# Reworking the start of the first projection: adaptive-modulation weights prefetched into a separate buffer, the first channel modulated directly on TensorE, and input weights loaded and split in quarters

A Trainium2 kernel in raw Bass, reviewed for correctness before it was run.

## The reference

~~~python
import math
import jax, jax.numpy as jnp
from jax import lax
import numpy as np
D_MODEL = 1024
BATCH = 1
SEQ = 1024
DEPTH = 1
CHUNK = 64
EPS = 1e-6
SB_HEADS = 8
SB_HEAD_DIM = 64
SB_WIDTH = SB_HEADS * SB_HEAD_DIM
SB_BLOCK = 128
DN_HEADS = 4
DN_HEAD_DIM = 128
DN_WIDTH = DN_HEADS * DN_HEAD_DIM
CONV_WIDTH = 4
DN_CHUNK = CHUNK
ADA_SCALE = 0.3
IN_SIZES = [SB_WIDTH] * 4 + [DN_WIDTH] * 4 + [DN_HEADS] * 2 + [D_MODEL] * 2
IN_COLS = sum(IN_SIZES)
IN_SPLITS = [int(s) for s in np.cumsum(IN_SIZES)[:-1]]
kernel_name = "hybrid_stickbreak_gated_deltanet_block"
def rms_norm(x, g):
    xf = x.astype(jnp.float32)
    y = xf * lax.rsqrt(jnp.mean(xf * xf, axis=-1, keepdims=True) + EPS)
    return (y * g.astype(jnp.float32)).astype(x.dtype)
def l2_norm(x):
    xf = x.astype(jnp.float32)
    return xf * lax.rsqrt(jnp.sum(xf * xf, axis=-1, keepdims=True) + EPS)
def to_heads(t, n, d):
    b, s, _ = t.shape
    return t.reshape(b, s, n, d).transpose(0, 2, 1, 3)
def from_heads(t):
    b, h, s, d = t.shape
    return t.transpose(0, 2, 1, 3).reshape(b, s, h * d)
def stick_breaking_attention(q, k, v):
    S = q.shape[2]
    scale = 1.0 / math.sqrt(SB_HEAD_DIM)
    outs = []
    for start in range(0, S, SB_BLOCK):
        end = start + SB_BLOCK
        qb = q[:, :, start:end].astype(jnp.float32)
        kb = k[:, :, :end].astype(jnp.float32)
        vb = v[:, :, :end].astype(jnp.float32)
        z = jnp.einsum('bhqd,bhkd->bhqk', qb, kb) * scale
        q_pos = start + jnp.arange(SB_BLOCK)
        k_pos = jnp.arange(end)
        valid = k_pos[None, :] < q_pos[:, None]
        log_keep = jnp.where(valid, jax.nn.log_sigmoid(-z), 0.0)
        later = lax.cumsum(log_keep, axis=3, reverse=True) - log_keep
        w = jnp.where(valid, jnp.exp(jax.nn.log_sigmoid(z) + later), 0.0)
        outs.append(jnp.einsum('bhqk,bhkd->bhqd', w, vb))
    return jnp.concatenate(outs, axis=2).astype(v.dtype)
def causal_short_conv(x, w):
    K, C = w.shape
    out = lax.conv_general_dilated(x, w[:, None, :], window_strides=(1,), padding=[(K - 1, 0)],
                                   dimension_numbers=('NWC', 'WIO', 'NWC'), feature_group_count=C)
    return jax.nn.silu(out)
def gated_delta_rule(q, k, v, beta, g):
    B, H, S, Dk = q.shape
    Dv = v.shape[-1]
    C = DN_CHUNK
    N = S // C
    f32 = jnp.float32
    q = q.astype(f32) * (Dk ** -0.5)
    k, v, beta, g = k.astype(f32), v.astype(f32), beta.astype(f32), g.astype(f32)
    q, k, v = (t.reshape(B, H, N, C, t.shape[-1]) for t in (q, k, v))
    beta = beta.reshape(B, H, N, C)
    g = jnp.cumsum(g.reshape(B, H, N, C), axis=-1)
    tril = jnp.tril(jnp.ones((C, C), dtype=bool))
    strict = jnp.tril(jnp.ones((C, C), dtype=bool), -1)
    decay = jnp.exp(jnp.where(tril, g[..., :, None] - g[..., None, :], -jnp.inf))
    k_beta = k * beta[..., None]
    v_beta = v * beta[..., None]
    m = jnp.where(strict, jnp.einsum('bhnid,bhnjd->bhnij', k_beta, k) * decay, 0.0)
    u = lax.linalg.triangular_solve(m, v_beta, left_side=True, lower=True, unit_diagonal=True)
    w = lax.linalg.triangular_solve(m, k_beta * jnp.exp(g)[..., None], left_side=True,
                                    lower=True, unit_diagonal=True)
    intra = jnp.where(tril, jnp.einsum('bhnid,bhnjd->bhnij', q, k) * decay, 0.0)
    xs = tuple(jnp.moveaxis(t, 2, 0) for t in (q, k, u, w, g, intra))
    def step(state, inp):
        qc, kc, uc, wc, gc, ac = inp
        v_new = uc - jnp.einsum('bhcd,bhde->bhce', wc, state)
        o = (jnp.einsum('bhcd,bhde->bhce', qc * jnp.exp(gc)[..., None], state)
             + jnp.einsum('bhij,bhje->bhie', ac, v_new))
        g_last = gc[..., -1]
        state = (state * jnp.exp(g_last)[..., None, None]
                 + jnp.einsum('bhcd,bhce->bhde', kc * jnp.exp(g_last[..., None] - gc)[..., None], v_new))
        return state, o
    _, o = lax.scan(step, jnp.zeros((B, H, Dk, Dv), f32), xs)
    return jnp.moveaxis(o, 0, 2).reshape(B, H, S, Dv)
def hybrid_layer(x, c, ada_w, ada_b, norm_g, w_in, sb_q_g, sb_k_g, conv_w, dn_a_log,
                 dn_dt_bias, dn_norm_g, w_branch_sb, w_branch_dn, w_out):
    B, S, _ = x.shape
    mod = jax.nn.silu(c) @ ada_w + ada_b
    shift, scale, gate = jnp.split(mod, 3, axis=-1)
    h = rms_norm(x, norm_g) * (1.0 + scale[:, None]) + shift[:, None]
    p = h @ w_in
    (sb_q, sb_k, sb_v, sb_z, dn_q, dn_k, dn_v, dn_z, dn_b, dn_a,
     merge_sb, merge_dn) = jnp.split(p, IN_SPLITS, axis=-1)
    qa = rms_norm(to_heads(sb_q, SB_HEADS, SB_HEAD_DIM), sb_q_g)
    ka = rms_norm(to_heads(sb_k, SB_HEADS, SB_HEAD_DIM), sb_k_g)
    va = to_heads(sb_v, SB_HEADS, SB_HEAD_DIM)
    o_sb = from_heads(stick_breaking_attention(qa, ka, va)) * jax.nn.silu(sb_z)
    qkv = causal_short_conv(jnp.concatenate([dn_q, dn_k, dn_v], axis=-1), conv_w)
    qb, kb, vb = jnp.split(qkv, 3, axis=-1)
    qb = l2_norm(to_heads(qb, DN_HEADS, DN_HEAD_DIM))
    kb = l2_norm(to_heads(kb, DN_HEADS, DN_HEAD_DIM))
    vb = to_heads(vb, DN_HEADS, DN_HEAD_DIM)
    beta = jax.nn.sigmoid(dn_b.astype(jnp.float32)).transpose(0, 2, 1)
    log_decay = (-jnp.exp(dn_a_log.astype(jnp.float32))
                 * jax.nn.softplus(dn_a.astype(jnp.float32) + dn_dt_bias.astype(jnp.float32)))
    log_decay = log_decay.transpose(0, 2, 1)
    o_dn = gated_delta_rule(qb, kb, vb, beta, log_decay)
    o_dn = o_dn.transpose(0, 2, 1, 3)
    z_dn = dn_z.reshape(B, S, DN_HEADS, DN_HEAD_DIM).astype(jnp.float32)
    o_dn = (rms_norm(o_dn, dn_norm_g) * jax.nn.silu(z_dn)).reshape(B, S, DN_WIDTH).astype(x.dtype)
    y = (jax.nn.sigmoid(merge_sb) * (o_sb @ w_branch_sb)
         + jax.nn.sigmoid(merge_dn) * (o_dn @ w_branch_dn))
    out = y @ w_out
    return x + gate[:, None] * out
def setup_inputs(seed: int = 0) -> dict:
    key = jax.random.key(seed)
    ks = jax.random.split(key, 16)
    f32 = jnp.float32
    D = D_MODEL
    nrm = lambda k, shape, s: jax.random.normal(k, shape, f32) * s
    dt = jnp.exp(jax.random.uniform(ks[10], (DEPTH, DN_HEADS), f32, math.log(1e-3), math.log(1e-1)))
    return {
        "x": nrm(ks[0], (BATCH, SEQ, D), 1.0),
        "c": nrm(ks[1], (BATCH, D), 1.0),
        "ada_w": nrm(ks[2], (DEPTH, D, 3 * D), ADA_SCALE * D ** -0.5),
        "ada_b": nrm(ks[3], (DEPTH, 3 * D), 0.02),
        "norm_g": 1.0 + nrm(ks[4], (DEPTH, D), 0.02),
        "w_in": nrm(ks[5], (DEPTH, D, IN_COLS), D ** -0.5),
        "sb_q_g": 1.0 + nrm(ks[6], (DEPTH, SB_HEAD_DIM), 0.02),
        "sb_k_g": 1.0 + nrm(ks[7], (DEPTH, SB_HEAD_DIM), 0.02),
        "conv_w": nrm(ks[8], (DEPTH, CONV_WIDTH, 3 * DN_WIDTH), CONV_WIDTH ** -0.5),
        "dn_a_log": jnp.log(jax.random.uniform(ks[9], (DEPTH, DN_HEADS), f32, 1.0, 16.0)),
        "dn_dt_bias": dt + jnp.log(-jnp.expm1(-dt)),
        "dn_norm_g": 1.0 + nrm(ks[11], (DEPTH, DN_HEAD_DIM), 0.02),
        "w_branch_sb": nrm(ks[12], (DEPTH, SB_WIDTH, D), SB_WIDTH ** -0.5),
        "w_branch_dn": nrm(ks[13], (DEPTH, DN_WIDTH, D), DN_WIDTH ** -0.5),
        "w_out": nrm(ks[14], (DEPTH, D, D), D ** -0.5),
    }
def reference(x, c, ada_w, ada_b, norm_g, w_in, sb_q_g, sb_k_g, conv_w, dn_a_log,
              dn_dt_bias, dn_norm_g, w_branch_sb, w_branch_dn, w_out):
    for l in range(DEPTH):
        x = hybrid_layer(x, c, ada_w[l], ada_b[l], norm_g[l], w_in[l], sb_q_g[l], sb_k_g[l],
                         conv_w[l], dn_a_log[l], dn_dt_bias[l], dn_norm_g[l],
                         w_branch_sb[l], w_branch_dn[l], w_out[l])
    return x
_drawn_inputs = setup_inputs
def setup_inputs(seed=0):
    import zlib
    import numpy as np
    out = dict(_drawn_inputs(seed))
    spreads = {}
    factors = {'ada_b': 6.337,
     'norm_g': 8.0,
     'sb_q_g': 8.0,
     'sb_k_g': 8.0,
     'dn_a_log': 6.049,
     'dn_dt_bias': 2.745,
     'dn_norm_g': 8.0}
    for name, (base, spread) in spreads.items():
        noise = np.random.default_rng([zlib.crc32(name.encode()), seed]).standard_normal(out[name].shape)
        drawn = base * np.exp(spread * noise) if base else spread * noise
        out[name] = __import__('jax').numpy.asarray(drawn.astype(out[name].dtype))
    for name, factor in factors.items():
        out[name] = (out[name] * factor).astype(out[name].dtype)
    return out
~~~

## The kernel before

This version passed the check below.

Parts that the change does not touch are left out, as marked.

~~~python
from contextlib import ExitStack
import numpy as np
import concourse.bass as bass
from concourse import mybir
F32 = mybir.dt.float32
F32R = mybir.dt.float32r
ALU = mybir.AluOpType
ACT = mybir.ActivationFunctionType
X = mybir.AxisListType.X
P = 128
EPS = 1e-6
MASKED = -(2.0 ** 100)
EXP_MAX = 40.0
KB = 1024
def constants():
    a = np.arange(P)
    row, col = a[:, None], a[None, :]
    blocks = [
        row == col,
        np.ones((P, P)),
        row >= col,
        row < col,
# ... lines 23 to 28 left out
def hybrid_block(nc, x, c, ada_w, ada_b, norm_g, w_in, sb_q_g, sb_k_g, conv_w, dn_a_log, dn_dt_bias,
                 dn_norm_g, w_branch_sb, w_branch_dn, w_out, const, out, upto=99):
    _, S, D = x.shape
    ST, KT = S // P, D // P
    SBW, DNW = w_branch_sb.shape[1], w_branch_dn.shape[1]
    HD = sb_q_g.shape[1]
    SBH = SBW // HD
    DND = dn_norm_g.shape[1]
    DNH = DNW // DND
    TAPS = conv_w.shape[1]
    assert (S, D, HD, DND, TAPS) == (1024, 1024, 64, 128, 4) and SBW == DNW == 512
    PAIRS = SBH // 2
    CT = 3 * DNW // P
    ZT = SBW // P
    COL_SBZ = 3 * SBW
    COL_DN = 4 * SBW
    COL_DNZ = COL_DN + 3 * DNW
    COL_BA = COL_DNZ + DNW
    COL_MSB = COL_BA + 2 * DNH
    COL_MDN = COL_MSB + D
    ctx = ExitStack()
    with ctx:
        base = (nc.sbuf_base + 31) // 32 * 32
        size = (nc.sbuf_usable_end - base) // 32 * 32
        ctx.enter_context(nc.sbuf_tensor("arena", [P, size // 4], F32))
# ... lines 54 to 61 left out
        def sem(name):
            return ctx.enter_context(nc.semaphore(name))
        psum = ctx.enter_context(nc.psum_tensor("psum", [P, 8, 512], F32))
# ... lines 65 to 75 left out
        V_C, V_NG, V_AB, V_CW, V_DG = 0, KT, 2 * KT, 5 * KT, 5 * KT + TAPS * CT
# ... lines 77 to 82 left out
        REND = size
        WB = 2 * DNH
        r = Region(R0, REND)
        rows = r("rows", [P, 3, ST, SBW])
        over_rows = Region(R0, r.at)
        xrow = over_rows("xrow", [P, ST, D])
        ada = Region(R0 + 24 * KB, R0 + 48 * KB)("ada", [P, 3, KT, 2, P])
        w1raw = r("w1raw", [P, 2, KT, 256 + WB])
        w1 = r("w1", [P, 2, 2, KT, 256 + WB], F32R)
        w1hi, w1lo = w1[:, 0], w1[:, 1]
        over_h = Region(r.at, r.at + 16 * KB)
        w12 = over_h("w12", [P, 2, KT, 256], F32R)
        w1hi2, w1lo2 = w12[:, 0], w12[:, 1]
        hst = r("hst", [P, 2, S])
        macc = r("macc", [P, 2, 256])
        r.at = over_h.at
        adag = r("adag", [P, 2, KT, P])
        gacc = r("gacc", [P, D])
        sq1 = r("sq1", [P, 2, SBW])
        adab = r("adab", [33, D])
        params = r("params", [89, P])
        small = lambda name, n, dt=F32: r(name, [P, n], dt)
        ss0, y0, rstd0 = small("ss0", ST), small("y0", ST), small("rstd0", ST)
        nt0 = r("nt0", [P, 2, ST // 2])
        g1, shift, ab1 = small("g1", KT), small("shift", KT), small("ab1", KT)
        ec = r("ec", [P, 2, KT])
        gain = r("gain", [P, 3, HD])
        ss1, y1 = small("ss1", ST * SBH), small("y1", ST * SBH)
        nt1 = r("nt1", [P, 2, ST * SBH])
        rstd1 = r("rstd1", [P, ST, SBH])
        r = Region(R0 + 48 * KB, R0 + 96 * KB)
        qk = r("qk", [P, 2, 3, 2, S], F32R)
        vsh = [Region(R0 + (73 + 8 * i) * KB, R0 + (81 + 8 * i) * KB)(f"vsh{i}", [P, ST, 256]) for i in range(2)]
# ... lines 116 to 123 left out
        NC, NW = 4, 6
# ... lines 125 to 138 left out
        NB = ST * DNH
        zst = high("zst", [P, 2, 512])
        inv = low("inv", [P, NB, P])
        AT = low("AT", [P, ST] + W4[1:])
# ... lines 143 to 187 left out
        o_dram = nc.dram_tensor("o_scratch", (ZT, P, S), F32, kind="Internal").ap()
        v_dram = nc.dram_tensor("v_scratch", (1 + S, SBW), F32, kind="Internal").ap()
        m_dram = nc.dram_tensor("m_scratch", (P, NB, P), F32, kind="Internal").ap()
        i_dram = nc.dram_tensor("i_scratch", (2, P, 32, 32), F32, kind="Internal").ap()
        z_dram = nc.dram_tensor("z_scratch", (2 * ZT + 2 * KT, P, S), F32, kind="Internal").ap()
        phase_end = sem("phase_end")
        act_chain, dve_chain = sem("act_chain"), sem("dve_chain")
        chained = {}
        def link(eng, chain, ins):
            chained[chain.name] = chained.get(chain.name, 0) + 1
            ins.then_inc(chain, 1)
            eng.wait_ge(chain, chained[chain.name])
        def end_phase(eng, n):
            eng.drain().then_inc(phase_end, 1)
            eng.wait_ge(phase_end, 5 * n)
        def newton(dve, total, scale, eps, y, tmp, outp, factor=1.0):
            a, b = tmp
            link(dve, dve_chain, nc.vector.tensor_scalar(a, total, scale, eps, ALU.mult, ALU.add))
            link(dve, dve_chain, nc.vector.tensor_tensor(b, y, y, ALU.mult))
            link(dve, dve_chain, nc.vector.tensor_tensor(a, a, b, ALU.mult))
            link(dve, dve_chain, nc.vector.tensor_scalar(a, a, -0.5 * factor, 1.5 * factor, ALU.mult, ALU.add))
            return nc.vector.tensor_tensor(outp, y, a, ALU.mult)
        def three(out_, lh, ll, rh, rl, first, last):
            nc.tensor.matmul(out_, lh, rh, start=first, stop=False)
            nc.tensor.matmul(out_, lh, rl, start=False, stop=False)
            return nc.tensor.matmul(out_, ll, rh, start=False, stop=last)
        def cast(ap):
            return ap.bitcast(F32)
        par_in = sem("par_in")
        const_in = sem("const_in")
        x_in = [sem(f"x_in{i}") for i in range(ST // 2)]
        ada_in = [sem(f"ada_in{i}") for i in range(3)]
        par_t, par_ok = sem("par_t"), sem("par_ok")
        ec_ok = sem("ec_ok")
        y_ok, xn_ok, xt_mm = (sem(n) for n in ("y_ok", "xn_ok", "xt_mm"))
        mod_part, mod_mm, mod_ok, hf_ok = (sem(n) for n in ("mod_part", "mod_mm", "mod_ok", "hf_ok"))
        hlo_ok = sem("hlo_ok")
        w1_in = [sem(f"w1_in{i}") for i in range(2)]
        w1_hi, w1_lo, r_mm, r_ok = (sem(n) for n in ("w1_hi", "w1_lo", "r_mm", "r_ok"))
        par1_in = sem("par1_in")
        adag_in = [sem(f"adag_in{i}") for i in range(2)]
        gate_part, gacc_ok, gate_mm = sem("gate_part"), sem("gacc_ok"), sem("gate_mm")
        ss1_ok, y1_ok, n1_ok = sem("ss1_ok"), sem("y1_ok"), sem("n1_ok")
        join_ok = sem("join_ok")
        const_v = const.rearrange("p (n q) -> p n q", q=P)
        w_v = w_in[0].rearrange("(t p) n -> p t n", p=P)
        ada_v = ada_w[0].rearrange("(t p) n -> p t n", p=P)
        x_v = x[0].rearrange("(t p) d -> p t d", p=P)
        out_v = out[0].rearrange("(t p) d -> p t d", p=P)
        NCH = 3 * SBW // 256
        FIRST = ST - 1
        def ada_of(kt):
            return ada[:, (kt + 1) % 3]
        def have_ada(eng, kt):
            eng.wait_ge(ada_in[kt % 3], 32 * (kt // 3 + 1))
        def sp_0(sp):
            def load_x(i):
                sp.dma_start(xrow[:, 2 * i:2 * i + 2, :], x_v[:, 2 * i:2 * i + 2, :]).then_inc(x_in[i], 16)
            load_x(0)
            sp.dma_start(ident[:], const_v[:, 0]).then_inc(const_in, 16)
            sp.dma_start(ones[:], const_v[:, 1]).then_inc(const_in, 16)
            for row0, n, src in (
                (V_C, KT, c[0].rearrange("(t p) -> t p", p=P)),
                (V_NG, KT, norm_g[0].rearrange("(t p) -> t p", p=P)),
                (V_AB, 3 * KT, ada_b[0].rearrange("(t p) -> t p", p=P)),
                (V_CW, TAPS * CT, conv_w[0].rearrange("k (t p) -> (k t) p", p=P)),
                (V_DG, 1, dn_norm_g),
            ):
                sp.dma_start(params[row0:row0 + n, :], src).then_inc(par_in, 16)
            for i in range(1, ST // 2):
                load_x(i)
            def load_ada(kt):
                if kt == 2:
                    sp.wait_ge(xt_mm, 2 * KT)
                elif kt == 4:
                    sp.wait_ge(mod_mm, 2)
                elif kt >= 3:
                    sp.wait_ge(mod_part, max(kt - 3, 1))
                for part in range(2):
                    n0 = D * part + P * kt
                    sp.dma_start(ada_of(kt)[:, :, part], ada_v[:, :, n0:n0 + P]).then_inc(ada_in[kt % 3], 16)
            load_ada(0)
            for half in range(2):
                for ch in range(2):
                    kts = slice(KT // 2 * half, KT // 2 * (half + 1))
                    sp.dma_start(w1raw[:, ch, kts, 0:256], w_v[:, kts, 256 * ch:256 * ch + 256]).then_inc(w1_in[half], 16)
                if half == 0:
                    load_ada(1)
            for kt in range(2, KT):
                load_ada(kt)
            load_w1(sp, 2)
            load_w1(sp, 3)
        def load_w1(sp, ch):
            sp.wait_ge(w1_lo, max(ch - 1, 2))
            sp.dma_start(w1raw[:, ch % 2, :, 0:256], w_v[:, :, 256 * ch:256 * ch + 256]).then_inc(w1_in[ch % 2], 16)
            if ch == NCH - 1:
                sp.dma_start(w1raw[:, ch % 2, :, 256:256 + WB], w_v[:, :, COL_BA:COL_BA + WB]).then_inc(w1_in[ch % 2], 16)
        def turned(half, kt):
            return bank((KT * half + kt) % FIRST)
        def pe_0(pe):
            pe.wait_ge(const_in, 32)
            pe.wait_ge(par_in, 80)
            nc.tensor.transpose(bank(7)[:, 0:89], params[:, :], ident[0:89, 0:89]).then_inc(par_t, 1)
            pe.wait_ge(par_ok, 1)
            for half in range(2):
                for kt in range(KT):
                    for i in range(ST // 2):
                        st = ST // 2 * half + i
                        if kt == 0:
                            pe.wait_ge(xn_ok, st + 1)
                        if i == 0 and KT * half + kt >= FIRST:
                            pe.wait_ge(xt_ok, KT * half + kt - FIRST + 1)
                        t = nc.tensor.transpose(turned(half, kt)[:, P * i:P * i + P], xrow[:, st, P * kt:P * kt + P], ident[:, :])
                    t.then_inc(xt_mm, 1)
        SAME = 64
        def mod_cols(part, n=1):
            return bank(7)[:, SAME * part:SAME * part + n]
        def modulation(pe, kt):
            if kt:
                pe.wait_ge(mod_ok, kt)
            if kt == 1:
                have_ada(pe, kt)
                for part in range(2):
                    for k in range(KT):
                        t = nc.tensor.matmul(mod_cols(part, SAME), ada_of(kt)[:, k, part],
                                             silu_c[:, k:k + 1].to_broadcast([P, SAME]), start=k == 0, stop=k == KT - 1)
                t.then_inc(mod_mm, 1)
                return
            pe.wait_ge(mod_part, max(kt, 1))
            for part in range(2):
                t = nc.tensor.matmul(mod_cols(part), macc[:, kt % 2, P * part:P * part + P], ones[:, 0:1],
                                     start=True, stop=True)
            t.then_inc(mod_mm, 1)
        def act_0(act):
            act.preload_act_table_set("natural_log_exp_and_others")
            act.wait_ge(par_ok, 1)
            nc.scalar.activation(ec[:, 0], paramT[:, V_C:V_C + KT], ACT.Exp, scale=-1.0).then_inc(ec_ok, 1)
            def norm(half):
                a, b = ST // 2 * half, ST // 2 * (half + 1)
                for st in range(a, b):
                    act.wait_ge(x_in[st // 2], 16)
                    if st >= 2:
                        act.wait_ge(sqx_ok, st - 1)
                    nc.scalar.activation(adag[:, st % 2].rearrange("p a b -> p (a b)"), xrow[:, st, :], ACT.Square,
                                         accum_out=ss0[:, st:st + 1]).then_inc(sqx_ok, 1)
                act.wait_ge(sqx_ok, b)
                link(act, act_chain, nc.scalar.activation(y0[:, a:b], ss0[:, a:b], ACT.Ln, bias=eps_ap[:, 0:1],
                                                          scale=1.0 / D))
                nc.scalar.activation(y0[:, a:b], y0[:, a:b], ACT.Exp, scale=-0.5).then_inc(y_ok, 1)
            def keep_turned(half, kt):
                act.wait_ge(xt_mm, KT * half + kt + 1)
                nc.scalar.copy(hturn[:, kt, 512 * half:512 * half + 512], turned(half, kt)).then_inc(xt_ok, 1)
            def high_w():
                act.wait_ge(w1_in[0], 32)
                nc.scalar.copy(w1hi[:, :, 0:KT // 2, 0:256], w1raw[:, :, 0:KT // 2, 0:256]).then_inc(w1_hi, 1)
            def modulate(kt):
                act.wait_ge(mod_mm, kt + 1)
                nc.scalar.activation(shift[:, kt:kt + 1], mod_cols(0), ACT.Identity,
                                     bias=paramT[:, V_AB + kt:V_AB + kt + 1])
                nc.scalar.activation(g1[:, kt:kt + 1], mod_cols(1), ACT.Identity, bias=ab1[:, kt:kt + 1],
                                     scale=paramT[:, V_NG + kt:V_NG + kt + 1]).then_inc(mod_ok, 1)
                act.wait_ge(mod_ok, kt + 1)
                act.wait_ge(xt_ok, KT + kt + 1)
                if kt >= 2:
                    act.wait_ge(hlo_ok, kt - 1)
                for h in (hst[:, kt % 2], hhi[:, kt]):
                    t = nc.scalar.activation(h, hturn[:, kt], ACT.Identity, bias=shift[:, kt:kt + 1],
                                             scale=g1[:, kt:kt + 1])
                t.then_inc(hf_ok, 1)
            norm(0)
            norm(1)
            for kt in range(KT):
                keep_turned(0, kt)
            for kt in range(KT // 2):
                keep_turned(1, kt)
            high_w()
            modulate(0)
            for kt in range(KT // 2, KT):
                keep_turned(1, kt)
            for kt in range(1, KT):
                modulate(kt)
        sqx_ok, xt_ok = sem("sqx_ok"), sem("xt_ok")
        def scale_rows(dve, half):
            a, b = ST // 2 * half, ST // 2 * (half + 1)
            dve.wait_ge(y_ok, half + 1)
            link(dve, dve_chain, newton(dve, ss0[:, a:b], 1.0 / D, EPS, y0[:, a:b], (nt0[:, 0], nt0[:, 1]),
                                        rstd0[:, a:b]))
            for st in range(a, b):
                nc.vector.tensor_scalar(xrow[:, st, :], xrow[:, st, :], rstd0[:, st:st + 1], None,
                                        ALU.mult).then_inc(xn_ok, 1)
        def dve_0(dve):
            def channel_sums(kt):
                have_ada(dve, kt)
                if kt >= 2:
                    dve.wait_ge(mod_mm, kt - 1)
                weighted_sum(dve, macc[:, kt % 2].rearrange("p (a b) -> p a b", a=2), ada_of(kt), mod_part)
            def high_w():
                dve.wait_ge(w1_in[1], 32)
                nc.vector.tensor_copy(w1hi[:, :, KT // 2:KT, 0:256], w1raw[:, :, KT // 2:KT, 0:256]).then_inc(w1_hi, 1)
            def low_h(kt):
                dve.wait_ge(hf_ok, kt + 1)
                nc.vector.tensor_tensor(hlo[:, kt], hst[:, kt % 2], cast(hhi[:, kt]), ALU.subtract).then_inc(hlo_ok, 1)
            def low_w(half):
                dve.wait_ge(w1_hi, half + 1)
                kts = slice(KT // 2 * half, KT // 2 * (half + 1))
                nc.vector.tensor_tensor(w1lo[:, :, kts, 0:256], w1raw[:, :, kts, 0:256], cast(w1hi[:, :, kts, 0:256]),
                                        ALU.subtract).then_inc(w1_lo, 1)
            dve.wait_ge(const_in, 32)
            nc.vector.memset(eps_ap[:], EPS)
            nc.vector.memset(no_value, 0.0)
            nc.vector.tensor_copy(identr[:], ident[:])
            dve.wait_ge(par_t, 1)
            nc.vector.tensor_copy(paramT[:], bank(7)[:, 0:89]).then_inc(par_ok, 1)
            dve.wait_ge(ec_ok, 1)
            link(dve, dve_chain, nc.vector.tensor_scalar(ec[:, 0], ec[:, 0], 1.0, None, ALU.add))
            link(dve, dve_chain, nc.vector.reciprocal(ec[:, 1], ec[:, 0]))
            link(dve, dve_chain, nc.vector.tensor_tensor(silu_c[:], paramT[:, V_C:V_C + KT], ec[:, 1], ALU.mult))
            nc.vector.scalar_tensor_tensor(out=ab1[:], in0=paramT[:, V_AB + KT:V_AB + 2 * KT], scalar=1.0,
                                           in1=paramT[:, V_NG:V_NG + KT], op0=ALU.add, op1=ALU.mult)
            scale_rows(dve, 0)
            scale_rows(dve, 1)
            channel_sums(0)
            low_w(0)
            low_h(0)
            high_w()
            low_w(1)
            channel_sums(2)
            for kt in range(1, KT):
                low_h(kt)
                if kt + 2 < KT:
                    channel_sums(kt + 2)
        def weighted_sum(dve, acc, weights, done):
            link(dve, dve_chain, nc.vector.tensor_scalar(acc, weights[:, 0], silu_c[:, 0:1], None, ALU.mult))
            for kt in range(1, KT):
                t = nc.vector.scalar_tensor_tensor(out=acc, in0=weights[:, kt], scalar=silu_c[:, kt:kt + 1],
                                                   in1=acc, op0=ALU.mult, op1=ALU.add)
                if kt < KT - 1:
                    link(dve, dve_chain, t)
            t.then_inc(done, 1)
        def width_1(ch):
            return 256 + WB if ch == NCH - 1 else 256
        def high_of(ch):
            return w1hi2 if ch == 2 else w1hi[:, ch % 2 if ch < 2 else (ch + 1) % 2 if ch < NCH - 1 else 0]
        def low_of(ch):
            return w1lo2 if ch == 2 else w1lo[:, ch % 2 if ch < 2 else (ch + 1) % 2 if ch < NCH - 1 else 0]
# ... lines 433 to 439 left out
        def high_1(dve, ch):
            dve.wait_ge(w1_in[ch % 2], 32 + 16 * (ch // 2 + (ch == NCH - 1)))
            slot_free(dve, ch)
            n = width_1(ch)
            nc.vector.tensor_copy(high_of(ch)[:, :, 0:n], w1raw[:, ch % 2, :, 0:n]).then_inc(w1_hi, 1)
        def low_1(pool, ch):
            pool.wait_ge(w1_hi, ch + 1)
            slot_free(pool, ch)
            n = width_1(ch)
            nc.gpsimd.tensor_tensor(low_of(ch)[:, :, 0:n], w1raw[:, ch % 2, :, 0:n], cast(high_of(ch)[:, :, 0:n]),
                                    ALU.subtract).then_inc(w1_lo, 1)
        def low_2(dve):
            dve.wait_ge(w1_hi, 3)
            nc.vector.tensor_tensor(w1lo2, w1raw[:, 0, :, 0:256], cast(w1hi2), ALU.subtract).then_inc(w1_lo, 1)
        def pool_0(pool):
            pass
        GG = D // P
        no_value = adab[32:33, 0:SBW]
        vd_out = sem("a_vd_out")
        v_in = [sem(f"a_v_in{i}") for i in range(2)]
        def sp_1(sp):
            sp.dma_start(gain[:, 0], sb_q_g.to_broadcast([P, HD])).then_inc(par1_in, 16)
            sp.dma_start(gain[:, 1], sb_k_g.to_broadcast([P, HD])).then_inc(par1_in, 16)
            sp.dma_start(alog[:], dn_a_log.to_broadcast([P, DNH])).then_inc(par1_in, 16)
            sp.dma_start(dtb[:], dn_dt_bias.to_broadcast([P, DNH])).then_inc(par1_in, 16)
            for g in range(GG):
                if g == 0:
                    sp.wait_ge(sqx_ok, ST)
                if g >= 2:
                    sp.wait_ge(gate_part, g - 1)
                sp.dma_start(adag[:, g % 2], ada_v[:, :, 2 * D + P * g:2 * D + P * g + P]).then_inc(adag_in[g % 2], 16)
                if g in (3, 7):
                    load_w1(sp, 4 + g // 7)
            sp.wait_ge(par1_in, 64)
            sp.dma_start(adab[0:1, :], ada_b[:, 2 * D:3 * D]).then_inc(par1_in, 16)
            sp.wait_ge(w1_lo, NCH)
            sp.dma_start(v_dram[0:1], no_value).then_inc(vd_out, 16)
            sp.wait_ge(r_mm, (NCH - 2) * ST)
            load_w3(sp, 0)
# ... lines 479 to 482 left out
        def half_v(i):
            return slice(256 * i, 256 * i + 256)
        def store_v(sp, i):
            sp.dma_start(v_dram[1:1 + S, half_v(i)].rearrange("(t p) n -> p t n", p=P), rows[:, 2, :, half_v(i)]
                         ).then_inc(vd_out, 16)
        def load_shifted(sp, i):
            sp.dma_start(vsh[i][:], v_dram[0:S, half_v(i)].rearrange("(t p) n -> p t n", p=P)).then_inc(v_in[i], 16)
        def first_chunks(pe):
            def tile(st, kt):
                w = [t[:, 0:2, kt, 0:256] for t in (w1hi, w1lo)]
                return three(bank(st), hhi[:, kt, P * st:P * st + P], hlo[:, kt, P * st:P * st + P], w[0], w[1],
                             kt == 0, kt == KT - 1)
            modulation(pe, 0)
            for kt in range(KT):
                if kt != 1 and kt + 1 < KT:
                    modulation(pe, kt + 1)
                pe.wait_ge(w1_hi, 1 + (kt >= KT // 2))
                pe.wait_ge(w1_lo, 1 + (kt >= KT // 2))
                pe.wait_ge(hf_ok, kt + 1)
                pe.wait_ge(hlo_ok, kt + 1)
                for i in range(FIRST):
                    st = (i + 2) % FIRST
                    if kt == 0:
                        pe.wait_ge(xt_ok, min(KT + 2 + i, 2 * KT))
                    t = tile(st, kt)
                    if kt == 1 and i == 2:
                        modulation(pe, 2)
                    if kt == KT - 1:
                        t.then_inc(r_mm, 1)
            pe.wait_ge(mod_ok, KT)
            for kt in range(KT):
                t = tile(FIRST, kt)
            t.then_inc(r_mm, 1)
        def gate_rows(pe):
            pe.wait_ge(r_ok, ST)
            pe.wait_ge(gacc_ok, 1)
# ... lines 519 to 521 left out
        def pe_1(pe):
            first_chunks(pe)
            for ch in range(2, NCH):
                if ch == NCH - 1:
                    gate_rows(pe)
                pe.wait_ge(w1_hi, ch + 1)
                pe.wait_ge(w1_lo, ch + 1)
                for st in range(ST):
                    n = (ch - 1) * ST + st
                    pe.wait_ge(r_ok, n - 2 if ch == 2 and st < 4 else n - 3)
                    for kt in range(KT):
                        h_hi, h_lo = (h[:, kt, P * st:P * st + P] for h in (hhi, hlo))
# ... lines 534 to 542 left out
        def act_1(act):
            for st in range(ST):
                act.wait_ge(r_mm, st + 1)
                t = (st + 2) % FIRST if st < FIRST else st
                nc.scalar.copy(rows[:, 0, t, :], bank(t)).then_inc(r_ok, 1)
            for n in range(ST, (NCH - 1) * ST):
                ch, st = n // ST + 1, n % ST
# ... lines 550 to 553 left out
                if ch == NCH - 1:
                    nc.scalar.copy(ba[:, st, :], bank(n % 4)[:, 256:256 + WB])
                    act.wait_ge(join_ok, n - 2 * ST + 1)
                    nc.scalar.copy(rows[:, 2, st, 256:512], bank(n % 4)[:, 0:256]).then_inc(r_ok, 1)
                else:
                    if ch == 4:
                        act.wait_ge(join_ok, n - 2 * ST + 1)
                    nc.scalar.copy(rows[:, 1 if ch == 2 else 2, st], bank(n % 4)).then_inc(r_ok, 1)
                if n in (2 * ST + 7, 4 * ST + 1):
                    act.wait_ge(ss1_ok, 1 if n < 4 * ST else 2)
                    link(act, act_chain, nc.scalar.activation(y1[:], ss1[:], ACT.Ln, bias=eps_ap[:, 0:1], scale=1.0 / HD))
                    nc.scalar.activation(y1[:], y1[:], ACT.Exp, scale=-0.5).then_inc(y1_ok, 1)
                    if n >= 4 * ST:
                        act.preload_act_table_set("sigmoid_and_others")
# ... lines 568 to 630 left out
        NF = 2 * ZT + 2 * KT
# ... lines 632 to 646 left out
        def used(eng, i):
# ... lines 648 to 651 left out
            else:
                eng.wait_ge(br_mm, 2 * (i - T6) + 2)
        def weights(i):
            return tuple(w3x) if i == 1 else (w3hi[:, i % 2], w3lo[:, i % 2])
        def load_w3(sp, i):
# ... lines 657 to 660 left out
        def split_hi(dve, i):
            dve.wait_ge(w3_in, loaded[i])
            if i >= 2:
                used(dve, i - 2)
            nc.vector.tensor_copy(weights(i)[0], w3raw[:]).then_inc(w3_hi, 1)
        def split_lo(pool, i):
            pool.wait_ge(w3_hi, i + 1)
            if i >= 2:
                used(pool, i - 2)
            hi, lo = weights(i)
            nc.gpsimd.tensor_tensor(lo, w3raw[:], cast(hi), ALU.subtract).then_inc(w3_lo, 1)
        def have_w3(pe, i):
            pe.wait_ge(w3_hi, i + 1)
# ... lines 674 to 684 left out
        PRE, MID, HOP, SOLVE, BACK, LEVEL, SCAN, TAIL = 3, 6, 32, 36, 40, 12, 11, 8
        AT_MID = PRE * ST
        AT_HOP = AT_MID + MID * ST
        AT_SOLVE = AT_HOP + HOP
        AT_BACK = AT_SOLVE + SOLVE
        AT_LEVEL = AT_BACK + BACK
        AT_SCAN = AT_LEVEL + LEVEL
        AT_TAIL = AT_SCAN + SCAN * ST
        BEFORE = 16
        PIECES = 2 * KT
        NPIECES = NF * PIECES
        AFTER = (F2 * PIECES + BEFORE + AT_TAIL + TAIL) // KT
# ... lines 697 to 716 left out
        FILL_BANK = 6
# ... lines 718 to 730 left out
        def copy_fill_2(act, step):
            done = sum(k for at, k in fill_at.items() if at <= step)
            if fill_at.get(step, 0) and done % KT == 0:
                m = done // KT - 1
                act.wait_ge(z_mm4, m + 1)
                if m >= 1:
                    act.wait_ge(z_out[(m - 1) % 2], 16 * ((m + 1) // 2))
                nc.scalar.copy(zst2, bank(FILL_BANK).rearrange("p (a b) -> p a b", b=P)).then_inc(zc_ok, 1)
                store_z(act, m, zst2)
        def copy_z(act, n):
            if n % KT == KT - 1:
                act.wait_ge(z_mm4, n // KT + 1)
                if n // KT >= 2:
                    act.wait_ge(z_out[n // KT % 2], 16 * (n // KT // 2))
                nc.scalar.copy(zst[:, n // KT % 2], fill_bank(n // KT)).then_inc(zc_ok, 1)
                store_z(act, n // KT, zst[:, n // KT % 2].rearrange("p (a b) -> p a b", b=P))
            if n % PIECES == 11 and fill_tile(n) + 2 <= T6:
# ... lines 748 to 755 left out
        NST = len(steps)
        PER = 2 * ST
# ... lines 758 to 774 left out
        TURNS = ((1, 0), (1, 1), (0, 1), (0, 0))
# ... lines 776 to 903 left out
        def act_2(act):
# ... lines 905 to 912 left out
            def keep(n):
                act.wait_ge(z_mm, n + 1)
                if n >= NC:
                    act.wait_ge(t_mm, first_tile[n - NC + 1])
                nc.scalar.activation(stick[:, n % NC, 0:keys(n)], z_cols(n), ACT.Sigmoid, scale=-1.0).then_inc(keep_ok, 1)
            def copy_w(n, a):
                t = tile_of[n, a]
# ... lines 920 to 922 left out
                w = min(512, keys(n) - 512 * a)
                nc.scalar.copy(wT_slots[t % NW][:, 0:w // P], t_cols(n, a).rearrange("p (a b) -> p a b", b=P)).then_inc(w_ok, 1)
            def copy_out(m):
                pair, qb, _ = steps[2 * m]
# ... lines 927 to 952 left out
        def dve_2(dve):
# ... lines 954 to 961 left out
            def scan(n):
                dve.wait_ge(keep_ok, n + 1)
                p_ = stick[:, n % NC, 0:keys(n)][:, ::-1]
                nc.vector.tensor_tensor_scan(p_, p_, floor[:, S - keys(n):S][:, ::-1], 1.0, ALU.mult,
                                             ALU.max).then_inc(scan_ok, 1)
            for u in range(4):
                low(u)
# ... lines 969 to 981 left out
        def pool_2(pool):
# ... lines 983 to 986 left out
            for pair in range(PAIRS):
# ... lines 988 to 990 left out
                nc.gpsimd.tensor_tensor(v, vsh[pair // 2][:, :, P * (pair % 2):P * (pair % 2) + P], v,
                                        ALU.subtract).then_inc(dv_ok, 1)
            pool.wait_ge(dv_ok, PAIRS)
            nc.gpsimd.memset(cast(qk[HD:P, 1, 2]), 0.0).then_inc(c2_ok, 1)
# ... lines 995 to 1009 left out
        def decays_in(dve):
# ... lines 1011 to 1014 left out
            ch(nc.vector.tensor_tensor(t1, a_in, dtb[:, None, :].to_broadcast([P, ST, DNH]), ALU.add))
            nc.vector.tensor_scalar(ldec[:], t1, EXP_MAX, None, ALU.min).then_inc(pre_a, 1)
            dve.wait_ge(pre_b, 1)
            ch(nc.vector.tensor_tensor(t1, t1, ldec[:], ALU.max))
# ... lines 1019 to 1056 left out
        def dve_3(dve):
# ... lines 1058 to 1060 left out
            for i in range(CT):
# ... lines 1062 to 1069 left out
                tap = [paramT[:, V_CW + CT * k + i:V_CW + CT * k + i + 1] for k in range(TAPS)]
                nc.vector.tensor_scalar(acc, xpad[:, i % 2, 0:S], tap[0], None, ALU.mult).then_inc(tap_ok, 1)
                for k in range(1, TAPS):
                    dve.wait_ge(tap_ok, 1 + TAPS * i + k)
# ... lines 1074 to 1309 left out
        def act_4(act):
# ... lines 1311 to 1322 left out
            def rsqrt():
                act.wait_ge(g["sq"], ST)
                link(act, act_chain, nc.scalar.activation(y4[:], ss4[:], ACT.Ln, bias=eps_ap[:, 0:1]))
                nc.scalar.activation(y4[:], y4[:], ACT.Exp, scale=-0.5).then_inc(g["y"], 1)
            def decay_exp(r):
                act.wait_ge(g["D"], r + 1)
                nc.scalar.activation(flat(AT[:, r]), bank(5), ACT.Exp).then_inc(g["dec"], 1)
            def copy_below_32(q):
                act.wait_ge(g["T32"], q + 1)
# ... lines 1332 to 1335 left out
            def copy_turn_64(e):
                act.wait_ge(g["X64"], e + 1)
                if e >= 1:
                    act.wait_ge(g["T64"], e)
                nc.scalar.copy(X64[:].rearrange("p n i -> p (n i)"), bank(4)[0:64]).then_inc(g["x64"], 1)
            def copy_below_64(e):
                act.wait_ge(g["T64"], e + 1)
                if e >= 1:
                    act.wait_ge(g["Y64"], e)
                nc.scalar.copy(T64[64:P].rearrange("p n i -> p (n i)"), bank(5)[64:P]).then_inc(g["c64"], 1)
            def copy_keys(r):
                act.wait_ge(g["ktr"], r + 1)
                if r >= 2:
                    act.wait_ge(g["SU"], r - 1)
                nc.scalar.copy(flat(kr[:, r % 2]), bank(5)).then_inc(g["kc"], 1)
            def scaled_queries(r):
                act.wait_ge(g["QS"], r + 1)
# ... lines 1353 to 1366 left out
            def rsqrt_out():
                act.wait_ge(g["oy"], 1)
                link(act, act_chain, nc.scalar.activation(yo[:], sso[:], ACT.Ln, bias=eps_ap[:, 0:1], scale=1.0 / DND))
                nc.scalar.activation(yo[:], yo[:], ACT.Exp, scale=-0.5).then_inc(g["oy"], 1)
            def copy_out_t(r):
                act.wait_ge(g["OT"], r + 1)
                nc.scalar.copy(dnT[:, 0:DNH, P * r:P * r + P], by_head(bank(r % 2))).then_inc(g["aOT"], 1)
            act.preload_act_table_set("natural_log_exp_and_others")
            z(-BEFORE, 0)
            act.wait_ge(g["cum"], 1)
            nc.scalar.activation(dec4[:].rearrange("p a s h -> p (a s h)"), bank(7)[:, 0:3 * NB], ACT.Exp).then_inc(g["e4"], 1)
            for r in range(ST):
                squares(r)
# ... lines 1380 to 1579 left out
        def load_gating(sp, step):
# ... lines 1581 to 1592 left out
            if ZT <= step < ZT + 2:
                kts = slice(KT // 2 * (step - ZT), KT // 2 * (step - ZT + 1))
                sp.dma_start(w7raw[0][:, kts], wout_v[:, kts, 0:512]).then_inc(w7_in[0], 16)
        def act_5(act):
            def silu_z(i):
                act.wait_ge(z_in[i % ZT], 32 if i < ZT else 48)
                nc.scalar.activation(zraw[:, i, :], zraw[:, i, :], ACT.Silu).then_inc(zs_silu, 1)
            def high_part(i):
                act.wait_ge(g_ok, i + 1)
                nc.scalar.copy(ohi[:, i, :], zraw[:, i, :]).then_inc(ohi_ok, 1)
            def gate_act(i):
                silu_z(i)
# ... lines 1605 to 1608 left out
        def dve_5(dve):
# ... lines 1610 to 1617 left out
            def low_part(i):
                dve.wait_ge(ohi_ok, i + 1)
                nc.vector.tensor_tensor(olo[:, i, :], zraw[:, i, :], cast(ohi[:, i, :]), ALU.subtract).then_inc(olo_ok, 1)
            def gate_dve(i):
                gated(i)
# ... lines 1623 to 1632 left out
        X_ROWS = 16
# ... lines 1634 to 1686 left out
        def pool_6(pool):
            def low(n):
                pool.wait_ge(y_hi, n + 1)
                nc.gpsimd.tensor_tensor(hlo[:, n // 2, rows_of(n % 2)], sg[:, n // 2 % 2, 0, rows_of(n % 2)],
                                        cast(hhi[:, n // 2, rows_of(n % 2)]), ALU.subtract).then_inc(y_lo, 1)
            for n in range(2 * KT):
                i, half = n // 2, n % 2
# ... lines 1694 to 1701 left out
        def split_w7(dve, n):
            half, kts = n // 2, slice(KT // 2 * (n % 2), KT // 2 * (n % 2 + 1))
            dve.wait_ge(w7_in[half], 32)
            raw = w7raw[half][:, kts]
            nc.vector.tensor_copy(w7hi[half][:, kts], raw).then_inc(w7_hi, 1)
            dve.wait_ge(w7_hi, n + 1)
            nc.vector.tensor_tensor(w7lo[half][:, kts], raw, cast(w7hi[half][:, kts]), ALU.subtract).then_inc(w7_lo, 1)
        def sp_7(sp):
            sp.wait_ge(br_mm, 2 * KT)
            for n in range(2 * ST + 4):
# ... lines 1712 to 1715 left out
                if n in (1, 2):
                    kts = slice(KT // 2 * (n - 1), KT // 2 * n)
                    sp.dma_start(w7raw[1][:, kts], wout_v[:, kts, 512:1024]).then_inc(w7_in[1], 16)
                m = n - 4
                if m >= 0:
# ... lines 1721 to 1787 left out
INPUTS = ["x", "c", "ada_w", "ada_b", "norm_g", "w_in", "sb_q_g", "sb_k_g", "conv_w", "dn_a_log", "dn_dt_bias",
          "dn_norm_g", "w_branch_sb", "w_branch_dn", "w_out"]
def kernel(**inputs):
# ... lines 1791 to 1795 left out
    args = [nc.dram_tensor(n, a.shape, mybir.dt.from_np(a.dtype), kind="ExternalInput").ap()
            for n, a in arrays.items()]
    out = nc.dram_tensor("out", inputs["x"].shape, F32, kind="ExternalOutput").ap()
# ... lines 1799 to 1801 left out
~~~

## The change

The change shortens the path to the first projection matmuls. Modulation weights for every third channel tile move to a buffer over `adag`, so they no longer wait for `xrow` to be transposed, and channel tile 0 is reduced directly on TensorE between the two transpose halves. The first two weight chunks are split in quarters (`load_tiles`, `high_w(q)`, `low_w(q)`), so the matmuls for `kt` 0 and 1 can start once two row tiles are ready. ScalarE takes over the first product of the channel sums for `kt` 3 to 7 (`first_sum`) and all the high-part copies of the first two weight chunks, which unloads VectorE.

~~~diff
--- before.py
+++ after.py
@@ -95,8 +95,9 @@
         w1hi2, w1lo2 = w12[:, 0], w12[:, 1]
         hst = r("hst", [P, 2, S])
         macc = r("macc", [P, 2, 256])
         r.at = over_h.at
+        ada_2 = Region(r.at, r.at + 8 * KB)("ada_2", [P, KT, 2, P])
         adag = r("adag", [P, 2, KT, P])
         gacc = r("gacc", [P, D])
         sq1 = r("sq1", [P, 2, SBW])
         adab = r("adab", [33, D])
@@ -219,9 +220,10 @@
         ada_in = [sem(f"ada_in{i}") for i in range(3)]
         par_t, par_ok = sem("par_t"), sem("par_ok")
         ec_ok = sem("ec_ok")
         y_ok, xn_ok, xt_mm = (sem(n) for n in ("y_ok", "xn_ok", "xt_mm"))
-        mod_part, mod_mm, mod_ok, hf_ok = (sem(n) for n in ("mod_part", "mod_mm", "mod_ok", "hf_ok"))
+        mod_first, mod_part, mod_mm, mod_ok, hf_ok = (sem(n) for n in ("mod_first", "mod_part", "mod_mm", "mod_ok", "hf_ok"))
+        w1q_hi, w1q_lo = sem("w1q_hi"), sem("w1q_lo")
         hlo_ok = sem("hlo_ok")
         w1_in = [sem(f"w1_in{i}") for i in range(2)]
         w1_hi, w1_lo, r_mm, r_ok = (sem(n) for n in ("w1_hi", "w1_lo", "r_mm", "r_ok"))
         par1_in = sem("par1_in")
@@ -236,9 +238,9 @@
         out_v = out[0].rearrange("(t p) d -> p t d", p=P)
         NCH = 3 * SBW // 256
         FIRST = ST - 1
         def ada_of(kt):
-            return ada[:, (kt + 1) % 3]
+            return ada_2[:] if kt % 3 == 2 else ada[:, (kt + 1) % 3]
         def have_ada(eng, kt):
             eng.wait_ge(ada_in[kt % 3], 32 * (kt // 3 + 1))
         def sp_0(sp):
             def load_x(i):
@@ -256,25 +258,26 @@
                 sp.dma_start(params[row0:row0 + n, :], src).then_inc(par_in, 16)
             for i in range(1, ST // 2):
                 load_x(i)
             def load_ada(kt):
-                if kt == 2:
-                    sp.wait_ge(xt_mm, 2 * KT)
-                elif kt == 4:
-                    sp.wait_ge(mod_mm, 2)
-                elif kt >= 3:
-                    sp.wait_ge(mod_part, max(kt - 3, 1))
+                if kt == 3:
+                    sp.wait_ge(mod_mm, 1)
+                elif kt >= 4:
+                    sp.wait_ge(mod_part, kt - 3)
                 for part in range(2):
                     n0 = D * part + P * kt
                     sp.dma_start(ada_of(kt)[:, :, part], ada_v[:, :, n0:n0 + P]).then_inc(ada_in[kt % 3], 16)
+            def load_tiles(a, b, done):
+                for ch in range(2):
+                    sp.dma_start(w1raw[:, ch, a:b, 0:256], w_v[:, a:b, 256 * ch:256 * ch + 256]).then_inc(done, 16)
             load_ada(0)
-            for half in range(2):
-                for ch in range(2):
-                    kts = slice(KT // 2 * half, KT // 2 * (half + 1))
-                    sp.dma_start(w1raw[:, ch, kts, 0:256], w_v[:, kts, 256 * ch:256 * ch + 256]).then_inc(w1_in[half], 16)
-                if half == 0:
-                    load_ada(1)
-            for kt in range(2, KT):
+            load_tiles(0, 2, const_in)
+            load_ada(1)
+            load_ada(2)
+            load_tiles(2, 4, w1_in[0])
+            load_ada(3)
+            load_tiles(4, KT, w1_in[1])
+            for kt in range(4, KT):
                 load_ada(kt)
             load_w1(sp, 2)
             load_w1(sp, 3)
         def load_w1(sp, ch):
@@ -289,8 +292,10 @@
             pe.wait_ge(par_in, 80)
             nc.tensor.transpose(bank(7)[:, 0:89], params[:, :], ident[0:89, 0:89]).then_inc(par_t, 1)
             pe.wait_ge(par_ok, 1)
             for half in range(2):
+                if half:
+                    modulation(pe, 0)
                 for kt in range(KT):
                     for i in range(ST // 2):
                         st = ST // 2 * half + i
                         if kt == 0:
@@ -304,43 +309,52 @@
             return bank(7)[:, SAME * part:SAME * part + n]
         def modulation(pe, kt):
             if kt:
                 pe.wait_ge(mod_ok, kt)
-            if kt == 1:
+            if kt == 0:
+                pe.wait_ge(ec_ok, 2)
                 have_ada(pe, kt)
                 for part in range(2):
                     for k in range(KT):
                         t = nc.tensor.matmul(mod_cols(part, SAME), ada_of(kt)[:, k, part],
                                              silu_c[:, k:k + 1].to_broadcast([P, SAME]), start=k == 0, stop=k == KT - 1)
                 t.then_inc(mod_mm, 1)
                 return
-            pe.wait_ge(mod_part, max(kt, 1))
+            pe.wait_ge(mod_part, kt)
             for part in range(2):
                 t = nc.tensor.matmul(mod_cols(part), macc[:, kt % 2, P * part:P * part + P], ones[:, 0:1],
                                      start=True, stop=True)
             t.then_inc(mod_mm, 1)
         def act_0(act):
             act.preload_act_table_set("natural_log_exp_and_others")
-            act.wait_ge(par_ok, 1)
-            nc.scalar.activation(ec[:, 0], paramT[:, V_C:V_C + KT], ACT.Exp, scale=-1.0).then_inc(ec_ok, 1)
             def norm(half):
                 a, b = ST // 2 * half, ST // 2 * (half + 1)
                 for st in range(a, b):
                     act.wait_ge(x_in[st // 2], 16)
                     if st >= 2:
                         act.wait_ge(sqx_ok, st - 1)
-                    nc.scalar.activation(adag[:, st % 2].rearrange("p a b -> p (a b)"), xrow[:, st, :], ACT.Square,
+                    nc.scalar.activation(hst[:, st % 2], xrow[:, st, :], ACT.Square,
                                          accum_out=ss0[:, st:st + 1]).then_inc(sqx_ok, 1)
+                    if st == 1:
+                        act.wait_ge(par_ok, 1)
+                        nc.scalar.activation(ec[:, 0], paramT[:, V_C:V_C + KT], ACT.Exp, scale=-1.0).then_inc(ec_ok, 1)
                 act.wait_ge(sqx_ok, b)
                 link(act, act_chain, nc.scalar.activation(y0[:, a:b], ss0[:, a:b], ACT.Ln, bias=eps_ap[:, 0:1],
                                                           scale=1.0 / D))
                 nc.scalar.activation(y0[:, a:b], y0[:, a:b], ACT.Exp, scale=-0.5).then_inc(y_ok, 1)
             def keep_turned(half, kt):
                 act.wait_ge(xt_mm, KT * half + kt + 1)
                 nc.scalar.copy(hturn[:, kt, 512 * half:512 * half + 512], turned(half, kt)).then_inc(xt_ok, 1)
-            def high_w():
-                act.wait_ge(w1_in[0], 32)
-                nc.scalar.copy(w1hi[:, :, 0:KT // 2, 0:256], w1raw[:, :, 0:KT // 2, 0:256]).then_inc(w1_hi, 1)
+            def high_w(q):
+                act.wait_ge((const_in, w1_in[0], w1_in[1], w1_in[1])[q], 32 if q else 64)
+                kts = slice(2 * q, 2 * q + 2)
+                nc.scalar.copy(w1hi[:, :, kts, 0:256], w1raw[:, :, kts, 0:256]).then_inc(w1q_hi if q < 2 else w1_hi, 1)
+            def first_sum(kt):
+                act.wait_ge(ec_ok, 2)
+                have_ada(act, kt)
+                act.wait_ge(mod_mm, kt - 1)
+                nc.scalar.activation(macc[:, kt % 2].rearrange("p (a b) -> p a b", a=2), ada_of(kt)[:, 0], ACT.Copy,
+                                     scale=silu_c[:, 0:1]).then_inc(mod_first, 1)
             def modulate(kt):
                 act.wait_ge(mod_mm, kt + 1)
                 nc.scalar.activation(shift[:, kt:kt + 1], mod_cols(0), ACT.Identity,
                                      bias=paramT[:, V_AB + kt:V_AB + kt + 1])
@@ -357,16 +371,19 @@
             norm(0)
             norm(1)
             for kt in range(KT):
                 keep_turned(0, kt)
-            for kt in range(KT // 2):
-                keep_turned(1, kt)
-            high_w()
+            high_w(0)
+            keep_turned(1, 0)
             modulate(0)
-            for kt in range(KT // 2, KT):
+            for kt in range(1, KT):
                 keep_turned(1, kt)
             for kt in range(1, KT):
                 modulate(kt)
+                if kt + 2 < KT:
+                    first_sum(kt + 2)
+                if kt < 4:
+                    high_w(kt)
         sqx_ok, xt_ok = sem("sqx_ok"), sem("xt_ok")
         def scale_rows(dve, half):
             a, b = ST // 2 * half, ST // 2 * (half + 1)
             dve.wait_ge(y_ok, half + 1)
@@ -377,48 +394,45 @@
                                         ALU.mult).then_inc(xn_ok, 1)
         def dve_0(dve):
             def channel_sums(kt):
                 have_ada(dve, kt)
-                if kt >= 2:
-                    dve.wait_ge(mod_mm, kt - 1)
-                weighted_sum(dve, macc[:, kt % 2].rearrange("p (a b) -> p a b", a=2), ada_of(kt), mod_part)
-            def high_w():
-                dve.wait_ge(w1_in[1], 32)
-                nc.vector.tensor_copy(w1hi[:, :, KT // 2:KT, 0:256], w1raw[:, :, KT // 2:KT, 0:256]).then_inc(w1_hi, 1)
+                if kt >= 3:
+                    dve.wait_ge(mod_first, kt - 2)
+                weighted_sum(dve, macc[:, kt % 2].rearrange("p (a b) -> p a b", a=2), ada_of(kt), mod_part, kt >= 3)
             def low_h(kt):
                 dve.wait_ge(hf_ok, kt + 1)
                 nc.vector.tensor_tensor(hlo[:, kt], hst[:, kt % 2], cast(hhi[:, kt]), ALU.subtract).then_inc(hlo_ok, 1)
-            def low_w(half):
-                dve.wait_ge(w1_hi, half + 1)
-                kts = slice(KT // 2 * half, KT // 2 * (half + 1))
+            def low_w(q):
+                dve.wait_ge(w1q_hi if q < 2 else w1_hi, q % 2 + 1)
+                kts = slice(2 * q, 2 * q + 2)
                 nc.vector.tensor_tensor(w1lo[:, :, kts, 0:256], w1raw[:, :, kts, 0:256], cast(w1hi[:, :, kts, 0:256]),
-                                        ALU.subtract).then_inc(w1_lo, 1)
+                                        ALU.subtract).then_inc(w1q_lo if q < 2 else w1_lo, 1)
             dve.wait_ge(const_in, 32)
             nc.vector.memset(eps_ap[:], EPS)
-            nc.vector.memset(no_value, 0.0)
             nc.vector.tensor_copy(identr[:], ident[:])
             dve.wait_ge(par_t, 1)
             nc.vector.tensor_copy(paramT[:], bank(7)[:, 0:89]).then_inc(par_ok, 1)
+            nc.vector.memset(no_value, 0.0)
             dve.wait_ge(ec_ok, 1)
             link(dve, dve_chain, nc.vector.tensor_scalar(ec[:, 0], ec[:, 0], 1.0, None, ALU.add))
             link(dve, dve_chain, nc.vector.reciprocal(ec[:, 1], ec[:, 0]))
-            link(dve, dve_chain, nc.vector.tensor_tensor(silu_c[:], paramT[:, V_C:V_C + KT], ec[:, 1], ALU.mult))
+            nc.vector.tensor_tensor(silu_c[:], paramT[:, V_C:V_C + KT], ec[:, 1], ALU.mult).then_inc(ec_ok, 1)
+            dve.wait_ge(ec_ok, 2)
             nc.vector.scalar_tensor_tensor(out=ab1[:], in0=paramT[:, V_AB + KT:V_AB + 2 * KT], scalar=1.0,
                                            in1=paramT[:, V_NG:V_NG + KT], op0=ALU.add, op1=ALU.mult)
             scale_rows(dve, 0)
             scale_rows(dve, 1)
-            channel_sums(0)
             low_w(0)
-            low_h(0)
-            high_w()
-            low_w(1)
-            channel_sums(2)
-            for kt in range(1, KT):
+            channel_sums(1)
+            for kt in range(KT):
                 low_h(kt)
+                if kt % 2 and kt < KT - 1:
+                    low_w(kt // 2 + 1)
                 if kt + 2 < KT:
                     channel_sums(kt + 2)
-        def weighted_sum(dve, acc, weights, done):
-            link(dve, dve_chain, nc.vector.tensor_scalar(acc, weights[:, 0], silu_c[:, 0:1], None, ALU.mult))
+        def weighted_sum(dve, acc, weights, done, begun=False):
+            if not begun:
+                link(dve, dve_chain, nc.vector.tensor_scalar(acc, weights[:, 0], silu_c[:, 0:1], None, ALU.mult))
             for kt in range(1, KT):
                 t = nc.vector.scalar_tensor_tensor(out=acc, in0=weights[:, kt], scalar=silu_c[:, kt:kt + 1],
                                                    in1=acc, op0=ALU.mult, op1=ALU.add)
                 if kt < KT - 1:
@@ -463,9 +477,9 @@
             sp.dma_start(alog[:], dn_a_log.to_broadcast([P, DNH])).then_inc(par1_in, 16)
             sp.dma_start(dtb[:], dn_dt_bias.to_broadcast([P, DNH])).then_inc(par1_in, 16)
             for g in range(GG):
                 if g == 0:
-                    sp.wait_ge(sqx_ok, ST)
+                    sp.wait_ge(mod_part, 5)
                 if g >= 2:
                     sp.wait_ge(gate_part, g - 1)
                 sp.dma_start(adag[:, g % 2], ada_v[:, :, 2 * D + P * g:2 * D + P * g + P]).then_inc(adag_in[g % 2], 16)
                 if g in (3, 7):
@@ -491,23 +505,20 @@
             def tile(st, kt):
                 w = [t[:, 0:2, kt, 0:256] for t in (w1hi, w1lo)]
                 return three(bank(st), hhi[:, kt, P * st:P * st + P], hlo[:, kt, P * st:P * st + P], w[0], w[1],
                              kt == 0, kt == KT - 1)
-            modulation(pe, 0)
             for kt in range(KT):
-                if kt != 1 and kt + 1 < KT:
+                if kt + 1 < KT:
                     modulation(pe, kt + 1)
-                pe.wait_ge(w1_hi, 1 + (kt >= KT // 2))
-                pe.wait_ge(w1_lo, 1 + (kt >= KT // 2))
+                pe.wait_ge(w1q_hi if kt < KT // 2 else w1_hi, 1 + kt % (KT // 2) // 2)
+                pe.wait_ge(w1q_lo if kt < KT // 2 else w1_lo, 1 + kt % (KT // 2) // 2)
                 pe.wait_ge(hf_ok, kt + 1)
                 pe.wait_ge(hlo_ok, kt + 1)
                 for i in range(FIRST):
                     st = (i + 2) % FIRST
                     if kt == 0:
                         pe.wait_ge(xt_ok, min(KT + 2 + i, 2 * KT))
                     t = tile(st, kt)
-                    if kt == 1 and i == 2:
-                        modulation(pe, 2)
                     if kt == KT - 1:
                         t.then_inc(r_mm, 1)
             pe.wait_ge(mod_ok, KT)
             for kt in range(KT):
~~~

## The check

The check is the build for the chip, then a run in the instruction-level simulator with its race detector on. The run must end, and the outputs must be finite and agree with the reference within bounds. The ways it can end:

A. it passes
B. a data race: two accesses to the same memory (SBUF, PSUM or DRAM) that nothing orders, a PSUM bank conflict among them
C. a semaphore race: a wait that different increments can meet, or an increment or clear that is not ordered with a wait and can change what the wait sees
D. deadlock or hang: instructions wait on each other for ever, whether the build finds the cycle, the simulator stops, or the run times out
E. NaN or inf turns up in an output or on the way
F. wrong values: finite, but they differ from the reference by more than the check allows
G. a read of memory that was never written or still holds another tile's data, or an access out of bounds
H. the build refuses the kernel: no space, an operand or instruction that the hardware rules do not allow, or a check of the builder such as low-precision accumulation
I. the chip stops the program with an error

## The review, before the run

**Least trusted: `const_in`.** It used to count only `ident` and `ones`, two DMAs of 16, so `wait_ge(const_in, 32)` on PE and DVE meant both had landed.

The change adds `load_tiles(0, 2, const_in)`, two more DMAs of 16, and the total becomes 64. ACT's `high_w(0)` waits for 64, which is unambiguous. PE and DVE still wait for 32.

Between `ones` and `load_tiles`, SP issues the five parameter loads, `load_x(1..3)` and `load_ada(0)`. None of them waits: `load_ada` waits only for `kt == 3` or `kt >= 4`. All four DMAs on `const_in` can therefore be in flight together.

A value of 32 can come from ident+ones, ident+tile, tile+tile or partial counts. The Trainium skill's DMA page says completion is not FIFO per issuing engine, and that in-flight DMAs sharing a semaphore can fill each other's count. PE could then transpose with an unfinished `ident`.

In time the constants will almost surely land first, but nothing orders it. Elsewhere the kernel avoids this:
- `x_in`, `ada_in` and `w1_in` are separate semaphores per slot.
- `split_w7` waits for the full 32 even for its first half.
- `sp.wait_ge(par1_in, 64)` precedes the `adab` load, which adds to `par1_in`. That wait guards no visible data, only the count.

**`ada_2`.** It is 8·2·128·4 = 8 KB, exactly over `adag`. Squares now go to `hst[:, st % 2]`, so nothing writes there before `load_ada(2)`. `load_ada(5)` waits for `mod_part` 2, and the first `adag` load waits for `mod_part` 5, the last read of `ada_2`. Safe.

**`ada` slots 1 and 2.** They lie at 32–48 KB, beyond the 32 KB of `xrow`. `kt` 3 waits for `mod_mm` 1, the PE reader of `kt` 0. `kt >= 4` waits for `mod_part` `kt - 3`. Each reuse of an `ada_in` semaphore follows the wait on its previous round. Safe.

**`macc`.** `kt` 1 and 2 are first uses. `first_sum(kt)` waits for `mod_mm` `kt - 1`, so the reader of `kt - 2` is done. DVE waits for `mod_first` `kt - 2`; PE waits for `mod_part` `kt`. The counts match for 1..7.

**`hst`.** Squares are guarded by `sqx_ok` before `modulate` reuses the buffer. Safe.

**`ec`, `silu_c`, `ab1`.** The second `ec_ok` increment follows DVE's wait for the first, so `ec_ok` is ordered. PE and ACT wait for 2. `ab1` is issued after that increment, but ACT reaches `modulate(0)` only after `xt_mm` 9, which needs `xn_ok` 8, later in DVE order. Safe.

**Quarter splits.** `w1q_hi`/`w1q_lo` reach 2 for q 0, 1; `w1_hi`/`w1_lo` reach 2 for q 2, 3. PE waits for 1,1,2,2 on each pair. `load_w1(2)` at `w1_lo` 2 follows all four quarters through in-order DVE and ACT completion. Later thresholds (`ch + 1`) are unchanged.

**Bank 7.** `modulation(0)` follows `par_ok`. Each later modulation waits for `mod_ok`. The two 64-column groups run one after the other. Safe.

**Deadlock.** SP blocks on `mod_mm` 1 before loading rows 4–7, but that needs only x, `ada` 0 and `ec_ok`. ACT's `modulate(0)` needs `xt_ok` 9, supplied by `keep_turned(1, 0)`. DVE `low_w(1)` needs `high_w(1)`, behind `first_sum(3)`, which needs `mod_mm` 2 and `ada` 3. All are reachable; the chain through `kt` 7 closes as well.

**Numerics and legality.** `ACT.Copy` with a `[P, 1]` scale does the same multiply in fp32. Three more semaphores could strain the budget, whose total is not visible.

Chances: A 17%, B 6%, C 68%, D 3%, E 1%, F 1%, G 1%, H 3%, I 0%.

Forecast: C

## The result

The version failed with a semaphore race.

~~~text
SemaphoreRace: DVE (I-7814) waits for semaphore $104 const_in >= 32, which can be met by SP (I-157) (incremented it to 16), SP (I-158) (incremented it to 32) and also by SP (I-158) (incremented it to 32), SP (I-169) (incremented it to 48): on hardware the wait may pass after either.
~~~

## The repair

A later version passed the same check. Against the failing version:

~~~diff
--- before.py
+++ after.py
@@ -264,18 +264,19 @@
                 elif kt >= 4:
                     sp.wait_ge(mod_part, kt - 3)
                 for part in range(2):
                     n0 = D * part + P * kt
                     sp.dma_start(ada_of(kt)[:, :, part], ada_v[:, :, n0:n0 + P]).then_inc(ada_in[kt % 3], 16)
             def load_tiles(a, b, done):
                 for ch in range(2):
                     sp.dma_start(w1raw[:, ch, a:b, 0:256], w_v[:, a:b, 256 * ch:256 * ch + 256]).then_inc(done, 16)
             load_ada(0)
+            sp.wait_ge(par_ok, 1)
             load_tiles(0, 2, const_in)
             load_ada(1)
             load_ada(2)
             load_tiles(2, 4, w1_in[0])
             load_ada(3)
             load_tiles(4, KT, w1_in[1])
             for kt in range(4, KT):
                 load_ada(kt)
             load_w1(sp, 2)
~~~

## Why

**The fault.** Before the change, `const_in` counted two DMAs, `ident` and `ones`, each adding 16. Its final value was 32, so the waits `pe.wait_ge(const_in, 32)` and `dve.wait_ge(const_in, 32)` could be met in only one way.

The change reuses that semaphore for the first quarter of the projection weights: `load_tiles(0, 2, const_in)` issues two more DMAs of 16. The final value becomes 64. ACT's new wait in `high_w(0)` asks for 64, which needs all four. The two older waits still ask for 32, now a partial count over four DMAs.

Nothing on SP holds the new DMAs back. After `ones`, SP issues five parameter loads, `load_x` for `i` 1 to 3, and two DMAs of `load_ada(0)`. `load_ada` waits only for `kt == 3` or `kt >= 4`. So `load_tiles` may be issued while `ident` and `ones` are in flight and before DVE or PE has passed its wait.

**The message, counted out.** With one instruction per `dma_start`, let I-157 and I-158 be `ident` and `ones`. Five parameter loads are I-159 to I-163, three `load_x` are I-164 to I-166, and `load_ada(0)` is I-167 and I-168. The next is I-169, the first DMA of `load_tiles(0, 2, const_in)`, which takes the count to 48.

The tool therefore says that 32 can come from `ident` plus `ones`, or from `ones` plus the first weight tile. As the tool counts it, `ident` need not have landed in the second case. DVE's next reader of it is `nc.vector.tensor_copy(identr[:], ident[:])`. PE has the same wait in front of its transpose of `params`. The message names only DVE's wait.

**The repair.** One line is added, `sp.wait_ge(par_ok, 1)`, between `load_ada(0)` and `load_tiles(0, 2, const_in)`. `par_ok` is raised by DVE's copy into `paramT`. In DVE code order that copy stands after DVE's `const_in` wait and after `dve.wait_ge(par_t, 1)`. `par_t` is raised by PE's transpose, which stands after PE's `const_in` wait.

So `par_ok` at 1 proves that both waits for 32 have been passed. Only then can SP issue the third and fourth increments, and 32 can again come only from `ident` plus `ones`. ACT's wait for 64 is unchanged and needs all four.

This cures the fault, because it orders the increments behind the waits. It adds no cycle: the copy needs only `const_in` and `par_in`, whose DMAs SP has already issued. Its price is that SP also holds back `load_ada(1)` and everything after it until `par_ok`; no timing is shown.

The rest of the change has no part in the failure: `ada_2`, `mod_first`, the direct modulation of tile 0, and the splits on `w1q_hi` and `w1q_lo`. The later version keeps all of it and passes. A separate semaphore for the first quarter, with ACT waiting for 32 on it, should also cure the fault without the stall, if the semaphore budget has room for one more (not run).

**Not settled.** No run shows a wrong value caused by this race, nor how close the early pass comes in time.

## On a chip

It could do harm in principle. The Trainium skill's DMA page says up to 16 SDMA engines each add one to the semaphore as their own share lands, and that DMAs in flight on one semaphore can fill each other's count; eight engines done with all four DMAs would give 32 while the other eight had not yet delivered `ident`, and DVE's copy into `identr` would then take a partly loaded identity. PE is less exposed: it also waits for `par_in` at 80, on loads issued after `ident`, one of them of 48 rows, which the page's rule puts on all 16 engines. The loads in between make so large a lag unlikely, and no chip run is shown.

## The review in hindsight

The review was right, and the deciding step was counting every increment of `const_in` against every wait: total 64, PE and DVE at 32, and no wait on SP between `ones` and `load_tiles`. That is the tool's complaint, down to the semaphore.

One step is loose: "A value of 32 can come from ident+ones, ident+tile, tile+tile or partial counts." The tool names a pair missing from that list, `ones` plus the first tile. For a chip, whole-DMA mixtures are doubtful as well. By the DMA page each engine's increment lands after all its earlier writes, and the 128-partition shapes put every one of these DMAs on all 16 engines. A tile that has counted its full 16 then implies that `ident` has landed. Only partial counts from engines running at different paces are the danger there. Nor does "PE could then transpose with an unfinished `ident`" weigh PE's other wait, `par_in` at 80, on loads issued after `ident`. The forecast did not depend on either.

The checks it closed as safe hold up as far as this check can see: the later version differs by one line and passes.

## What to carry to other kernels

When a new DMA is added to an existing semaphore, list every wait on that semaphore, including those in code the change does not touch. Where nothing orders the new DMAs behind the counted ones or behind the wait, a wait for less than the total that the DMAs in flight can bring it to is ambiguous, even if it was the total before. Give the new DMAs their own semaphore, or hold their issue behind an event that proves the older waits have passed, as `par_ok` does here. The order of issue on one queue does not count as that proof.
